# A change to a kernel

A Trainium2 kernel in Tile. Each change is traced through the code before it is run; then its result is given, and at the end why.

## The inputs

From the reference program:

~~~python
D_MODEL = 1024
BATCH = 1
SEQ = 512
DEPTH = 2
N_MIXERS = 2
EPS = 1e-6
HYENA_ORDER = 2
HYENA_EMB_DIM = 33
HYENA_BANDS = (HYENA_EMB_DIM - 1) // 2
HYENA_FILTER_HIDDEN = 64
HYENA_SHORT_CONV = 3
HYENA_FAST_DECAY_PCT = 0.3
HYENA_SLOW_DECAY_PCT = 1.5
HYENA_DECAY_TARGET = 1e-2
HYENA_N_DIRS = 2
MLA_HEADS = 8
QK_NOPE = 128
QK_ROPE = 64
V_HEAD = 128
Q_LORA = 256
KV_LORA = 128
ROPE_THETA = 10000.0
Q_BLOCK = 128
SOFTMAX_SCALE = 1.0 / math.sqrt(QK_NOPE + QK_ROPE)
N_EXPERTS = 16
EXPERT_FF = 1024
EC_CAPACITY_FACTOR = 2
kernel_name = 'hybrid_hyena_mla_ecmoe_encoder'
~~~

The reference program's inputs, by name, type and shape:

~~~text
x: float32 [1, 512, 1024]
c: float32 [1, 1024]
positions: int32 [1, 512]
ada_w: float32 [2, 1024, 6144]
ada_b: float32 [2, 6144]
norm_mix_g: float32 [2, 1024]
norm_ffn_g: float32 [2, 1024]
hy_w_in: float32 [1, 1024, 3072]
hy_b_in: float32 [1, 3072]
hy_conv_w: float32 [1, 3, 3072]
hy_conv_b: float32 [1, 3072]
hy_f_w1: float32 [1, 33, 64]
hy_f_b1: float32 [1, 64]
hy_f_w2: float32 [1, 64, 64]
hy_f_b2: float32 [1, 64]
hy_f_w3: float32 [1, 64, 2048]
hy_f_freq: float32 [1, 64]
hy_f_bias: float32 [1, 1, 1024]
hy_w_out: float32 [1, 1024, 1024]
hy_b_out: float32 [1, 1024]
mla_w_in: float32 [1, 1024, 448]
mla_q_norm_g: float32 [1, 256]
mla_w_qb: float32 [1, 256, 1536]
mla_kv_norm_g: float32 [1, 128]
mla_w_kvb: float32 [1, 128, 2048]
mla_w_out: float32 [1, 1024, 1024]
moe_w_router: float32 [2, 1024, 16]
moe_w_gate: float32 [2, 16, 1024, 1024]
moe_w_up: float32 [2, 16, 1024, 1024]
moe_w_down: float32 [2, 16, 1024, 1024]
final_norm_g: float32 [1024]
~~~

## The kernel

This version passes the check below. Parts that the changes do not touch are left out, as marked.

~~~python
import math
from contextlib import ExitStack
import concourse.bass as bass
import concourse.tile as tile
from concourse import mybir
from concourse.masks import make_identity
FT = mybir.dt.float32
FR = mybir.dt.float32r
BF16 = mybir.dt.bfloat16
I32 = mybir.dt.int32
U32 = mybir.dt.uint32
AF = mybir.ActivationFunctionType
OP = mybir.AluOpType
AX = mybir.AxisListType
P = 128
D = 1024
T = 512
NC = T // P
KD = D // P
HL = 512
EPS = 1e-6
NE = 16
CAP = 64
FF = 1024
HEADS = 8
SM_SCALE = 1.0 / math.sqrt(192.0)
TWO_PI = 2.0 * math.pi
MAGIC = 12582912.0
PI_A = 6.28125
PI_B = TWO_PI - PI_A
def build(tc, ins, out, dbg=None):
    nc = tc.nc
    ctx = ExitStack()
    with ctx:
        _build(ctx, tc, nc, ins, out, dbg)
def _build(ctx, tc, nc, I, out, dbg):
    V, S, G, TE = nc.vector, nc.scalar, nc.gpsimd, nc.tensor
    per = ctx.enter_context(tc.tile_pool(name="per", bufs=1))
    big = ctx.enter_context(tc.tile_pool(name="big", bufs=17))
    med = ctx.enter_context(tc.tile_pool(name="med", bufs=4))
    t2p = ctx.enter_context(tc.tile_pool(name="t2p", bufs=13))
    sm = ctx.enter_context(tc.tile_pool(name="sm", bufs=1))
    psp = ctx.enter_context(tc.tile_pool(name="psp", bufs=8, space=bass.MemoryType.PSUM))
    def slot(shape, name, dt=FT):
        return big.tile(shape, dt, name=name, tag="S")
    def t2(name, shape=None, dt=FT):
        return t2p.tile(shape or [P, HL], dt, name=name, tag="t2")
    def t4(shape, name):
        return med.tile(shape, FT, name=name, tag="t4")
    def bank(name="bk"):
        return psp.tile([P, HL], FT, name=name, tag="bk")
    def tap(name, ap):
        if dbg and name in dbg:
            nc.sync.dma_start(dbg[name], ap)
    def dram(name):
        return I[name]
    TT = V.tensor_tensor
    load = nc.sync.dma_start
    def split(hi, lo, src):
        S.copy(hi, src)
        TT(lo, src, hi.bitcast(FT), op=OP.subtract)
    def mm3(ps, terms):
        n = len(terms)
        for i, (ah, al, bh, bl) in enumerate(terms):
            TE.matmul(ps, ah, bh, start=(i == 0), stop=False)
            TE.matmul(ps, ah, bl, start=False, stop=False)
            TE.matmul(ps, al, bh, start=False, stop=(i == n - 1))
    def dview(name):
        return dram(name)[0].rearrange("(p o) -> p o", o=1)
    zf = t2("zf")
    load(zf[0:33, :], dram("k_zf"))
    wf = sm.tile([64, 3, 64], FT, name="wf")
    load(wf[0:33, 0, :], dram("hy_f_w1")[0])
    fb = sm.tile([P, 3], FT, name="fb")
# ... lines 75 to 94 left out
    def ada_load(l, g, k):
        w_v = dram("ada_w")[l].rearrange("(k p) n -> p k n", p=P)
        w = slot([P, 2048], "ada_w")
        load(w, w_v[:, k, g * 2048:(g + 1) * 2048])
        ada_q.append((l, g, k, w))
    dl = slot([P, D], "dl")
    load(dl, dram("k_delta").rearrange("(o n) -> o n", o=1).to_broadcast([P, D]))
    tq = sm.tile([P, 4], FT, name="tq")
    load(tq, dram("k_tq"))
    ada_load(0, 0, 0)
    fbias = per.tile([P, D], FT, name="fbias", tag="gbc")
    load(fbias[0:1], dram("hy_f_bias")[0])
    x_sb = per.tile([P, NC, D], FT, name="x_sb")
# ... lines 108 to 111 left out
    pos_i = sm.tile([4, P], I32, name="pos_i")
# ... lines 113 to 122 left out
    wrs = per.tile([P, 2, KD, NE], FT, name="wrs")
    ivf = sm.tile([P, 32], FT, name="ivf")
    Cm, Sm, IC, IS = (dft[:, i] for i in range(4))
    def late_loads():
        load(dft[:, 2:4], dram("k_dft")[2:4].rearrange("s r q m -> q s r m"))
        for l in range(2):
            load(wrs[:, l], dram("moe_w_router")[l].rearrange("(k p) e -> p k e", p=P))
        load(ivf, dram("k_invf").rearrange("(o n) -> o n", o=1).to_broadcast([P, 32]))
    ident = per.tile([P, P], FT, name="ident")
    make_identity(nc, ident)
    half = per.tile([P, NC], FT, name="half")
    V.memset(half, -0.5)
    iota1 = per.tile([P, CAP], FT, name="iota1")
    G.iota(iota1, pattern=[[1, CAP]], base=1, channel_multiplier=0, allow_small_or_imprecise_dtypes=True)
    ones = per.tile([P, P], FT, name="ones")
    V.memset(ones, 1.0)
    ones_b = per.tile([P, P], BF16, name="ones_b")
    V.memset(ones_b, 1.0)
    tri0 = t2("tri0", [P, P])
    G.iota(tri0, pattern=[[1, P]], base=0, channel_multiplier=-1, allow_small_or_imprecise_dtypes=True)
    tri_b = per.tile([P, P], BF16, name="tri_b")
    V.tensor_scalar(tri_b, tri0, 0.0, None, op0=OP.is_ge)
    sel16 = per.tile([P, NE], FT, name="sel16")
# ... lines 146 to 148 left out
    cols1 = per.tile([P, 120], FT, name="cols1")
    cols2 = per.tile([P, 43], FT, name="cols2")
    ab = per.tile([P, 96], FT, name="ab")
    pos_c = per.tile([P, NC], FT, name="pos_c")
# ... lines 153 to 157 left out
    gq = cols2[:, 40:42]
    gkv = cols2[:, 42:43]
    csr = per.tile([P, KD, 32], FT, name="csr")
    mods = {}
    def ada_step():
        l, g, k, w = ada_q.pop(0)
        if k == 0:
            ada_acc[l, g] = bank("ada")
        acc = ada_acc[l, g]
        for j in range(4):
            TE.matmul(acc[32 * j:32 * j + 32, :], csr[:, k, :], w[:, j * HL:(j + 1) * HL],
                      start=(k == 0), stop=(k == KD - 1))
        if k == KD - 1:
            row = t2("adarow")
            S.copy(row, acc)
            return lambda: ada_cols(l, g, row)
        return None
    def ada_cols(l, g, row):
        pt = bank("adat")
        for i in range(4):
            TE.transpose(pt[:, i * P:(i + 1) * P], row[:, i * P:(i + 1) * P], ident)
        col = per.tile([P, 4, 4], FT, name=f"mod{l}{g}")
        o = l * 48 + g * 16
        V.tensor_add(col, pt.rearrange("p (i j x) -> p j i x", i=4, x=32)[:, :, :, 0],
                     ab[:, o:o + 16].rearrange("p (j i) -> p j i", i=4))
        mods[l, g] = col.rearrange("p j i -> p (j i)")
    def bcast_cols(col8):
        dst = per.tile([P, D], FT, name="gbc", tag="gbc")
        for h in range(2):
            pb = bank("bc")
            for i in range(4):
                k = h * 4 + i
                dg = sm.tile([P, P], FT, name="dgp", tag="dgp", bufs=2)
                V.tensor_scalar(dg, ident, col8[:, k:k + 1], None, op0=OP.mult)
                TE.matmul(pb[:, i * P:(i + 1) * P], ones, dg, start=True, stop=True)
            S.copy(dst[:, h * HL:(h + 1) * HL], pb)
        return dst
    def scale_cols(col8, g, name):
        a = per.tile([P, KD], FT, name=name)
        V.scalar_tensor_tensor(a, col8, 1.0, g, op0=OP.add, op1=OP.mult)
        return a
    def rstd_of(src, n, width, name, late=False):
        ss = sm.tile([P, n], FT, name=name + "_ss")
        for c in range(n):
            scr = t2("scr").bitcast(BF16)
            S.activation(scr[:, 0:width], src(c), AF.Square, accum_out=ss[:, c:c + 1])
        def fin():
            r = sm.tile([P, n], FT, name=name + "_r")
            V.tensor_scalar(r, ss, 1.0 / width, EPS, op0=OP.mult, op1=OP.add)
            G.tensor_tensor(r, r, half[:, 0:n], op=OP.pow)
            return r
        return fin if late else fin()
    def diags(r, n):
        dg = t2("dg", [P, 4, P])
        for c in range(n):
            V.tensor_scalar(dg[:, c, :], ident, r[:, c:c + 1], None, op0=OP.mult)
        return dg
    def normed(r):
        xh = [slot([P, 2, D], "xh") for _ in range(2)]
        for c in range(NC):
            S.activation(xh[c // 2][:, c % 2, :], x_sb[:, c, :], AF.Copy, scale=r[:, c:c + 1])
        return xh
    def normed_T(xh):
        xT = [slot([P, 4, T], "xhT") for _ in range(2)]
        for k in range(KD):
            pt = bank("hmt")
            for c in range(NC):
                TE.transpose(pt[:, c * P:(c + 1) * P], xh[c // 2][:, c % 2, k * P:(k + 1) * P], ident)
            (V.tensor_copy if k % 2 else S.copy)(xT[k // 4][:, k % 4, :], pt)
        return xT
    def modulated(xT, A, B):
        hi = [slot([P, 4, T], "hmh", FR) for _ in range(2)]
        lo = [slot([P, 4, T], "hml", FR) for _ in range(2)]
        for k in range(KD):
            x_, h_, l_ = (t[k // 4][:, k % 4, :] for t in (xT, hi, lo))
            S.activation(h_, x_, AF.Identity, scale=A[:, k:k + 1], bias=B[:, k:k + 1])
            full = t2("hmf")
            (G if k in (3, 6) else V).tensor_scalar(full, x_, A[:, k:k + 1], B[:, k:k + 1], op0=OP.mult, op1=OP.add)
            if k:
                TT(*prev, op=OP.subtract)
            prev = (l_, full, h_.bitcast(FT))
        TT(*prev, op=OP.subtract)
        return lambda k: (hi[k // 4][:, k % 4, :], lo[k // 4][:, k % 4, :])
    def reduce_angle(dst, a, shift):
# ... lines 242 to 253 left out
    def f_layer(lhsT, rhs, i, n, dst):
        pb = bank("f")
        TE.matmul(pb[0:n, :], lhsT, rhs, start=True, stop=True)
        ang = t2("fang")
        V.tensor_scalar(ang[0:n], pb[0:n, :], fb[0:n, i:i + 1], fb[0:n, 2:3], op0=OP.add, op1=OP.mult)
        red = t2("fred")
        reduce_angle(red[0:n], ang[0:n], 0.0)
        S.activation(dst[0:n], red[0:n], AF.Sin)
    region = ExitStack()
    ET = mybir.EngineType
    region.enter_context(tc.manual_schedule(engines={ET.DVE, ET.Activation, ET.PE, ET.Pool}))
    h1 = t2("fh")
    f_layer(wf[0:33, 0, :], zf[0:33, :], 0, 64, h1)
    w3h = slot([P, 2048], "w3h", FR)
    w3l = slot([P, 2048], "w3l", FR)
    for h in range(2):
        s_ = slice(h * D, (h + 1) * D)
        S.copy(w3h[:, s_], w3r[:, s_])
        G.tensor_tensor(w3l[:, s_], w3r[:, s_], w3h[:, s_].bitcast(FT), op=OP.subtract)
    h2 = t2("fh")
    f_layer(wf[:, 1:3, :].rearrange("p a f -> p (a f)"), h1[0:64, :], 1, P, h2)
    b = bank()
    TE.transpose(b[:, 128:171], v2[0:43, :], ident[0:43, 0:43])
    V.tensor_copy(cols2, b[:, 128:171])
    hs = t2("fhs", None, FR)
    S.copy(hs, h2)
    TT(hs[64:128], h2[64:128], hs[64:128].bitcast(FT), op=OP.subtract)
    hfb = [[slot([P, 4, HL], f"hfb{d}{h}") for h in range(2)] for d in range(2)]
    decs = {}
    def decay(r):
        decs[r] = t4([P, D], "dec")
        S.activation(decs[r], dl, AF.Exp, scale=tq[:, r:r + 1])
    for r in (0, 2, 1, 3):
        decay(r)
    for r in (0, 2, 1, 3):
        for h in range(2):
            sl = slice(h * HL, (h + 1) * HL)
            pair = []
            for d in range(2):
                pb = bank("f3")
                ws_ = slice(d * D + h * HL, d * D + (h + 1) * HL)
                TE.matmul(pb, hs[:, r * P:(r + 1) * P], w3h[:, ws_], start=True, stop=False)
                TE.matmul(pb, hs[:, r * P:(r + 1) * P], w3l[:, ws_], start=False, stop=True)
                dst = t2("fd") if r % 2 == 0 else hfb[d][h][:, r, :]
                V.tensor_mul(dst, pb, decs[r][:, sl])
# ... lines 299 to 302 left out
            if r % 2 == 0:
                G.tensor_tensor(hfb[0][h][:, r, :], pair[0], pair[1], op=OP.add)
                G.tensor_tensor(hfb[1][h][:, r, :], pair[0], pair[1], op=OP.subtract)
        if r == 2:
            x_rstd = rstd_of(lambda c: x_sb[:, c, :], NC, D, "xn", late=True)
            S.activation(csr, cols2[:, 0:8, None].to_broadcast([P, KD, 32]), AF.Silu)
    r0 = x_rstd()
# ... lines 310 to 318 left out
    w1b = per.tile([P, 24], FT, name="w1b")
    edge = per.tile([P, 24, 2], FT, name="edge")
# ... lines 321 to 326 left out
    NQ = 4
    QW = D // NQ
    def butterflies(b01, b23, dst, eng):
        cp = t2("ecp")
        S.copy(cp, b23)
        sm_, df = t2("bsum", [P, 2, 2, P]), t2("bdif", [P, 2, 2, P])
        TT(sm_.rearrange("p a s n -> p (a s n)"), b01, cp, op=OP.add)
        TT(df.rearrange("p a s n -> p (a s n)"), b01, cp, op=OP.subtract)
        TT(dst[:, 0], sm_[:, 0], sm_[:, 1], op=OP.add)
        TT(dst[:, 1], sm_[:, 0], sm_[:, 1], op=OP.subtract)
        bb, d = df[:, 0], df[:, 1]
        eng(dst[:, 2, 0], bb[:, 0], d[:, 1], op=OP.subtract)
        eng(dst[:, 2, 1], bb[:, 1], d[:, 0], op=OP.add)
        eng(dst[:, 3, 0], bb[:, 0], d[:, 1], op=OP.add)
        eng(dst[:, 3, 1], bb[:, 1], d[:, 0], op=OP.subtract)
    Ks = []
    def filter_chunk(ch, late=False):
        h, o = divmod(ch * P, HL)
        sl = slice(o, o + P)
        if ch % 2 == 0:
            Ks.append(slot([P, 2, 4, 2, P], "K"))
        pbs = [bank("ek") for _ in range(2)]
        for r in range(4):
            rb = (4 - r) % 4
            pc_, ps_ = (pbs[r // 2][:, (r % 2) * 256 + j * P:(r % 2) * 256 + (j + 1) * P] for j in range(2))
            if r % 2 == 0:
                TE.matmul(pc_, Cm[:, r, :], hfb[0][h][:, r, sl], start=True, stop=True)
                TE.matmul(ps_, Sm[:, r, :], hfb[1][h][:, r, sl], start=True, stop=True)
            else:
                TE.matmul(pc_, Cm[:, r, :], hfb[0][h][:, r, sl], start=True, stop=False)
                TE.matmul(pc_, Cm[:, rb, :], hfb[1][h][:, rb, sl], start=False, stop=True)
                TE.matmul(ps_, Sm[:, r, :], hfb[0][h][:, r, sl], start=True, stop=False)
                TE.matmul(ps_, Sn[:, rb, :], hfb[1][h][:, rb, sl], start=False, stop=True)
        tail = lambda K=Ks[-1]: butterflies(pbs[0], pbs[1], K[:, ch % 2], G.tensor_tensor)
        if late:
# ... lines 362 to 369 left out
    PRE = 4
    win_v = dram("hy_w_in")[0].rearrange("(k p) n -> p k n", p=P)
    todo = [(0, g, k) for k in range(KD) for g in (1, 2)] + [(1, 0, k) for k in range(KD)]
    def ada_more(n):
        for _ in range(n):
            if todo:
                ada_load(*todo.pop(0))
    def fill(n):
        for _ in range(n):
            if fins:
                fins.pop(0)()
            if ada_q:
                f = ada_step()
                if f:
                    fins.append(f)
    raws = {}
    order = [(2, 0), (1, 0), (0, 0), (2, 1), (1, 1), (0, 1), (2, 2), (1, 2), (2, 3), (1, 3), (0, 2), (0, 3)]
    def fetch_raw(n):
        while len(raws) < min(n, len(order)):
            o, q = order[len(raws)]
            w = slot([P, KD, QW], "win")
            load(w, win_v[:, :, o * D + q * QW:o * D + (q + 1) * QW])
            raws[o, q] = w
    def split_unit(o, q, i):
        ws = slot([P, 2, KD, P], "wsp", FR)
        src = raws[o, q][:, :, i * P:(i + 1) * P]
        S.copy(ws[:, 0], src)
        G.tensor_tensor(ws[:, 1], src, ws[:, 0].bitcast(FT), op=OP.subtract)
        return ws
    def conv_chunk(ws, cc, dst):
        pb = bank("u")
        mm3(pb, [(ws[:, 0, k], ws[:, 1, k], *hm(k)) for k in range(KD)])
        S.activation(dst, pb, AF.Identity, bias=w1b[:, cc:cc + 1], scale=cw[1][:, cc:cc + 1])
        V.scalar_tensor_tensor(dst[:, 1:T], pb[:, 0:T - 1], cw[0][:, cc:cc + 1], dst[:, 1:T], op0=OP.mult, op1=OP.add)
        V.scalar_tensor_tensor(dst[:, 0:T - 1], pb[:, 1:T], cw[2][:, cc:cc + 1], dst[:, 0:T - 1], op0=OP.mult, op1=OP.add)
        V.tensor_add(dst[:, 0:T:T - 1], dst[:, 0:T:T - 1], edge[:, cc, :])
    def z_T(z):
        pz = bank("pz")
        zv = z.rearrange("p (q r) -> p r q", r=4)
        for r in range(4):
            TE.transpose(pz[:, r * P:(r + 1) * P], zv[:, r, :], ident)
        zt = t2("zt", [P, 4, P])
        S.copy(zt.rearrange("p r n -> p (r n)"), pz)
        return zt
    def z_dft(ch, zt):
        eng = TT if ch >= 7 else G.tensor_tensor
        pbs = [bank("ez") for _ in range(2)]
        for r in range(4):
            for j, M in ((0, Cm), (1, Sm)):
                o = (r % 2) * 256 + j * P
                TE.matmul(pbs[r // 2][:, o:o + P], M[:, r, :], zt[:, r, :], start=True, stop=True)
        Pz = t4([P, 4, 2, P], "Pz")
        butterflies(pbs[0], pbs[1], Pz, TT)
        K = Ks[ch // 2][:, ch % 2]
# ... lines 424 to 427 left out
        TT(md, Pz[:, :, 1], K[:, :, 0], op=OP.mult)
        TT(ma, ma, mb, op=OP.subtract)
        TT(mc, mc, md, op=OP.add)
        for s_, y in ((mb, ma), (md, mc)):
            eng(s_[:, 0::2], y[:, 0::2], y[:, 1::2], op=OP.add)
            eng(s_[:, 1::2], y[:, 0::2], y[:, 1::2], op=OP.subtract)
        Gz = Pz
        for j, s_ in ((0, mb), (1, md)):
            eng(Gz[:, 0, j], s_[:, 0], s_[:, 2], op=OP.add)
            eng(Gz[:, 2, j], s_[:, 0], s_[:, 2], op=OP.subtract)
        eng(Gz[:, 1, 0], mb[:, 1], md[:, 3], op=OP.add)
        eng(Gz[:, 1, 1], md[:, 1], mb[:, 3], op=OP.subtract)
        eng(Gz[:, 3, 0], mb[:, 1], md[:, 3], op=OP.subtract)
        eng(Gz[:, 3, 1], md[:, 1], mb[:, 3], op=OP.add)
        return Gz
    yTs = []
    def inverse(ch, Gz, x0):
        if ch % 2 == 0:
            yTs.append(slot([P, 2, 2, T], "yT", FR))
        py = bank("py")
        for r in range(4):
            for g, M in ((0, IC), (1, IS)):
                TE.matmul(py[:, r * P:(r + 1) * P], Gz[:, r, g], M[:, r, :], start=(g == 0), stop=(g == 1))
        xv = x0.rearrange("p (q r) -> p r q", r=4)
        TT(xv, py.rearrange("p (r q) -> p r q", r=4), xv, op=OP.mult)
        split(yTs[ch // 2][:, ch % 2, 0], yTs[ch // 2][:, ch % 2, 1], x0)
    def add_gated(c, h, pb, g1bc):
        sl = slice(h * HL, (h + 1) * HL)
        tm = t2("tm")
        V.tensor_mul(tm, pb, g1bc[:, sl])
        V.tensor_add(x_sb[:, c, sl], x_sb[:, c, sl], tm)
    class OutProj:
        def __init__(self, w_dram, lhs, lo_eng):
            self.w_v = w_dram.rearrange("(k p) n -> p k n", p=P)
            self.raw, self.ws, self.lhs, self.lo = [], [], lhs, lo_eng
            self.pb = {}
        def fetch(self):
            a = len(self.raw)
            w = slot([P, 2, D], "wo")
            load(w, self.w_v[:, 2 * a:2 * a + 2, :])
            self.raw.append(w)
        def split(self):
            w = self.raw[len(self.ws)]
            h, lo = slot([P, 2, D], "woh", FR), slot([P, 2, D], "wol", FR)
            for i in range(2):
                S.copy(h[:, i], w[:, i])
                (TT if i else self.lo)(lo[:, i], w[:, i], h[:, i].bitcast(FT), op=OP.subtract)
            self.ws.append((h, lo))
        def part(self, c, h, a):
            if (c, h) not in self.pb:
                self.pb[c, h] = bank("po")
            pb = self.pb[c, h]
            wh, wl = self.ws[a]
            cs_, hs_ = slice(c * P, (c + 1) * P), slice(h * HL, (h + 1) * HL)
            for i in range(2):
                k = 2 * a + i
                ah, al = (t[:, cs_] for t in self.lhs(k))
                TE.matmul(pb, ah, wh[:, i, hs_], start=(k == 0), stop=False)
                TE.matmul(pb, ah, wl[:, i, hs_], start=False, stop=False)
                TE.matmul(pb, al, wh[:, i, hs_], start=False, stop=(k == KD - 1))
    CH = [(c, h) for c in range(NC) for h in range(2)]
    class WeightStream:
        def __init__(self, l):
            self.items = [(l, n, e, a) for e in range(NE) for n in ("moe_w_gate", "moe_w_up", "moe_w_down") for a in range(4)]
            self.tiles = []
        def fetch(self, n):
            while len(self.tiles) < min(n, len(self.items)):
                l, name, e, a = self.items[len(self.tiles)]
                src = dram(name)[l, e].rearrange("(k p) n -> p k n", p=P)
                if (e, name) == (NE - 1, "moe_w_down"):
                    w = slot([P, 4, HL], "w")
                    k0 = 4 * (a % 2)
                    load(w, src[:, k0:k0 + 4, (a // 2) * HL:(a // 2 + 1) * HL])
                else:
                    w = slot([P, 2, FF], "w")
                    load(w, src[:, 2 * a:2 * a + 2, :])
                self.tiles.append(w)
        def get(self, e, m):
            self.fetch((e * 3 + m + 1) * 4)
            ts = self.tiles[(e * 3 + m) * 4:(e * 3 + m) * 4 + 4]
            if (e, m) == (NE - 1, 2):
                return lambda k, h: ts[2 * h + k // 4][:, k % 4, :]
            return lambda k, h: ts[k // 2][:, k % 2, h * HL:(h + 1) * HL]
    def moe_prep(l, A2, B2):
        wra = t2("wra", [P, KD, 32])
        V.memset(wra, 0.0)
        TT(wra[:, :, 0:NE], wrs[:, l], A2[:, :, None].to_broadcast([P, KD, NE]), op=OP.mult)
        B2r = t4([P, KD, P], "B2r")
        V.tensor_copy(B2r, B2[:, :, None].to_broadcast([P, KD, P]))
        pbz = bank("rb")
        for k in range(KD):
            TE.matmul(pbz[:, 0:NE], B2r[:, k, :], wrs[:, l, k, :], start=(k == 0), stop=(k == KD - 1))
        rb = sm.tile([P, NE], FT, name="rbias")
        V.tensor_copy(rb, pbz[:, 0:NE])
        return wra, rb
    class Router:
        def __init__(self, l, A2, B2):
            self.l, self.A2, self.B2 = l, A2, B2
            self.wra, self.rb = moe_prep(l, A2, B2)
            self.ss = sm.tile([P, NC, 2], FT, name="xss")
            self.r = sm.tile([P, NC], FT, name="xn_r")
            self.lg = sm.tile([P, NC, NE], FT, name="lgt")
            self.cand, self.sorts = None, []
        def half(self, c, h):
            scr = t2("scr").bitcast(BF16)
            S.activation(scr[:, 0:HL], x_sb[:, c, h * HL:(h + 1) * HL], AF.Square, scale=1.0 / 32.0,
                         accum_out=self.ss[:, c, h:h + 1])
        def chunk(self, c):
            ss, r, lg = self.ss, self.r[:, c:c + 1], self.lg[:, c, :]
            if self.cand is None:
                self.cand = t2("cand")
                self.top = self.cand[0:NE, HL - CAP:HL]
            xT = t4([P, KD, P], "x1T")
            for kh in range(2):
                pt = bank("x1t")
                for i in range(4):
                    k = kh * 4 + i
                    TE.transpose(pt[:, i * P:(i + 1) * P], x_sb[:, c, k * P:(k + 1) * P], ident)
                (V.tensor_copy if kh else S.copy)(xT[:, 4 * kh:4 * kh + 4, :], pt.rearrange("p (i q) -> p i q", i=4))
            V.scalar_tensor_tensor(r, ss[:, c, 0:1], EPS, ss[:, c, 1:2], op0=OP.add, op1=OP.add)
            G.tensor_tensor(r, r, half[:, 0:1], op=OP.pow)
            pl = bank("lg")
            for rr in range(2):
                for j in range(4):
                    TE.matmul(pl[32 * j:32 * j + 32, 0:P], self.wra[:, rr * 4 + j, :], xT[:, rr * 4 + j, :],
                              start=(rr == 0), stop=(rr == 1))
            part = t2("lpart", [P, P])
            V.tensor_copy(part, pl[:, 0:P])
            TE.matmul(pl[:, P:P + NE], part, sel16, start=True, stop=True)
            V.scalar_tensor_tensor(lg, pl[:, P:P + NE], r, self.rb, op0=OP.mult, op1=OP.add)
            mx = sm.tile([P, 3], FT, name="lmx", tag="lmx", bufs=2)
            V.tensor_reduce(out=mx[:, 0:1], in_=lg, op=OP.max, axis=AX.X)
# ... lines 560 to 562 left out
            V.tensor_scalar(lg, lg, mx[:, 2:3], None, op0=OP.mult)
            TE.transpose(pl[0:NE, 2 * P:3 * P], lg, ident)
            o = (0, P, 2 * P + CAP, 0)[c]
            n = CAP if c else 0
            cand = self.cand[0:NE, o:o + n + P]
            V.tensor_copy(cand[:, n:], pl[0:NE, 2 * P:3 * P])
            o = (P, 2 * P + CAP, 0, HL - CAP)[c]
            self.sorts.append((self.cand[0:NE, o:o + CAP], cand))
        def sort(self):
            dst, cand = self.sorts.pop(0)
            for i in range(0, CAP, 8):
                V.max(out=dst[:, i:i + 8], in_=cand)
                if i + 8 < CAP:
                    V.match_replace(out=cand, in_to_replace=dst[:, i:i + 8], in_values=cand, imm_value=-1.0)
    def moe(rt, g2, ws, early, on_half, on_chunk):
        A2, B2, r, lg = rt.A2, rt.B2, rt.r, rt.lg
        pf = bank("pf")
        TE.transpose(pf[:, HL - NE:HL], rt.top[:, CAP - 1:CAP].to_broadcast([NE, P]), ident[0:NE, 0:NE])
        thr = pf[:, None, HL - NE:HL].to_broadcast([P, NC, NE])
        m2 = sm.tile([P, 2, NC, NE], BF16, name="m2")
        TT(m2[:, 0], lg, thr, op=OP.is_gt)
        TT(m2[:, 1], lg, thr, op=OP.is_equal)
        pv = pf[:, 0:2 * NC * NE].rearrange("p (s c e) -> p s c e", s=2, c=NC)
        TE.matmul(pv, tri_b, m2, start=True, stop=False)
        for c in range(1, NC):
            TE.matmul(pv[:, :, c:], ones_b, m2[:, :, 0:NC - c], start=False, stop=False)
        for c in range(NC):
            TE.matmul(pv[:, 1], ones_b, m2[:, 0, c:c + 1].to_broadcast([P, NC, NE]), start=False, stop=(c == NC - 1))
        sv2 = sm.tile([P, 2, NC, NE], FT, name="sv2")
# ... lines 592 to 596 left out
        def hots(dst, pr, f):
            for e in range(2):
                for c in range(NC):
                    V.tensor_scalar(dst[:, c, e, :], iota1, sv[:, c, 2 * pr + e:2 * pr + e + 1], f(c, 2 * pr + e),
                                    op0=OP.is_equal, op1=OP.mult)
            return dst
        def gather_hots(pr):
            return hots(t2("ohT", [P, NC, 2, CAP]), pr, lambda c, e: r[:, c:c + 1])
        def gather(q, ohT):
            pg = bank("pg")
            for c in range(NC):
                for kh in range(2):
                    TE.matmul(pg[64 * kh:64 * kh + 64, :], ohT[:, c, q, :], x_sb[:, c, kh * HL:(kh + 1) * HL],
                              start=(c == 0), stop=(c == NC - 1))
            xg = t2("xg")
            S.copy(xg[:, 0:256], pg[:, 0:256])
            V.tensor_copy(xg[:, 256:512], pg[:, 256:512])
            pt = bank("pgt")
            for i in range(4):
                TE.transpose(pt[:, i * P:(i + 1) * P], xg[:, i * P:(i + 1) * P], ident)
            xs = t2("xs", [P, KD, CAP])
            for i in range(4):
                for kh in range(2):
                    k, o = 4 * kh + i, i * P + 64 * kh
                    if kh:
                        V.tensor_scalar(xs[:, k, :], pt[:, o:o + 64], A2[:, k:k + 1], B2[:, k:k + 1], op0=OP.mult, op1=OP.add)
                    else:
                        S.activation(xs[:, k, :], pt[:, o:o + 64], AF.Identity, bias=B2[:, k:k + 1], scale=A2[:, k:k + 1])
            return xs
        def scatter_hots(pr):
            og = t4([P, NC, 4, CAP], "og")
            last = pr + 1 == NE // 2
            hots(og[:, :, 0:4:2] if last else og[:, :, 0:2], pr, lambda c, e: lg[:, c, e:e + 1])
# ... lines 630 to 635 left out
            for o0 in starts:
                po = bank("oh")
                for c in range(NC):
                    TE.transpose(po[:, c * P:(c + 1) * P], og[:, c, o0:o0 + 2].rearrange("p e s -> p (e s)"), ident)
                o = t2("oh")
                S.copy(o, po)
                oh.append(o)
            return oh
# ... lines 644 to 657 left out
        def hid_T(sg):
            ph = bank("ph")
            for i in range(4):
                TE.transpose(ph[:, i * P:(i + 1) * P], sg[:, i * P:(i + 1) * P], ident)
            hT = t2("hT", [P, 4, 2, CAP])
            S.copy(hT.rearrange("p i f c -> p (i f c)"), ph)
            return hT
        def down(e, q, hT, pye):
            wd = ws.get(e, 2)
            alone = e >= NE - 2
            kd = [(k, dh) for k in range(KD) for dh in range(2)]
            if alone:
                kd.sort(key=lambda t: (t[1], t[0]) if e == NE - 1 else (t[0] // 2, t[1], t[0]))
            for k, dh in kd:
                f, i = divmod(k, 4)
                po = 64 * (k % 2 if alone else q ^ dh)
                TE.matmul(pye[dh][po:po + 64, :], hT[:, i, f, :], wd(k, dh),
                          start=(k < 1 + alone), stop=(k > KD - 2 - alone))
        def scatter(pye, oh, last=None):
# ... lines 677 to 685 left out
            def scaled(dh):
                yes[dh] = t2("ye")
                V.tensor_mul(yes[dh], pye[dh], gb[0][:, dh * HL:(dh + 1) * HL])
            scaled(0)
            if not last:
                scaled(1)
            for c, dh in cd:
                if len(yes) < 2 and c == 2:
                    scaled(1)
                pb = bank("sc")
                TE.matmul(pb, oh[dh][:, c * P:(c + 1) * P], yes[dh], start=True, stop=True)
                sl = slice(dh * HL, (dh + 1) * HL)
                V.tensor_add(dst[c // 2][:, c % 2, sl], src[c // 2][:, c % 2, sl], pb)
                if last:
# ... lines 700 to 702 left out
        for pr in range(NE // 2):
# ... lines 704 to 725 left out
            ss = sm.tile([P, NC, 2], FT, name="xs2", tag="xs2", bufs=2)
            def lastc(c, dh):
                scr = t2("scr").bitcast(BF16)
                S.activation(scr[:, 0:HL], x_sb[:, c, dh * HL:(dh + 1) * HL], AF.Square, scale=1.0 / 32.0,
                             accum_out=ss[:, c, dh:dh + 1])
                if not dh:
                    on_half(c)
                else:
                    r = sm.tile([P, 1], FT, name="xr", tag="xr", bufs=4)
                    V.scalar_tensor_tensor(r, ss[:, c, 0:1], EPS, ss[:, c, 1:2], op0=OP.add, op1=OP.add)
                    G.tensor_tensor(r, r, half[:, 0:1], op=OP.pow)
                    on_chunk(c, r)
# ... lines 738 to 747 left out
    while ada_q:
        f = ada_step()
    t_ = filter_chunk(2, late=True)
    f()
    A1 = scale_cols(mods[0, 0][:, 8:16], gmix[0], "A1")
    t3_ = filter_chunk(3, late=True)
    hm = modulated(xT, A1, mods[0, 0][:, 0:8])
    t_()
# ... lines 756 to 761 left out
    def do_T(ch):
        zts[ch] = z_T(cvs.pop(ch))
    def do_dft(ch):
        Gzs[ch] = z_dft(ch, zts.pop(ch))
    def do_inv(ch):
        inverse(ch, Gzs.pop(ch), x0s.pop(ch))
    for ch in range(PRE, KD):
        tasks.append((ch - PRE, filter_chunk, ch))
    raw_pos = {k: i for i, k in enumerate(order)}
    for u, (o, q, i) in enumerate(units):
# ... lines 772 to 795 left out
        if u == 22:
            op0.split()
    op0.split()
    op0.fetch()
    op0.fetch()
# ... lines 801 to 805 left out
    g1bc = bcast_cols(mods[0, 1][:, 0:8])
    bo = t4([P, D], "bo")
    load(bo, dram("hy_b_out").to_broadcast([P, D]))
    A2 = scale_cols(mods[0, 2][:, 0:8], gffn[0], "A2")
# ... lines 810 to 813 left out
    for _, f, ch in tasks[:-1]:
        f(ch)
    op0.split()
    for c, h in CH[:4]:
        op0.part(c, h, 1)
    tasks[-1][1](tasks[-1][2])
    op0.split()
    V.tensor_mul(bo, bo, g1bc)
    for c in range(NC):
# ... lines 823 to 838 left out
    rt.chunk(NC - 1)
    for _ in range(2):
        rt.sort()
    tap("x1", x_sb)
    m10 = mods[1, 0]
    A1b = scale_cols(m10[:, 8:16], gmix[1], "A1b")
    win_s, wqs, xhs = [], [], []
    rots = []
    todo += [(1, g, k) for g in (1, 2) for k in range(KD)]
    def mla_early():
        stream0.fetch(16 * 12)
        raw = []
        for a in range(2):
            w = slot([P, 4, 448], "mwin")
            load(w, dram("mla_w_in")[0].rearrange("(k p) n -> p k n", p=P)[:, 4 * a:4 * a + 4, :])
            raw.append(w)
        ang = t2("ang", [P, NC, 32])
        for c in range(NC):
            V.tensor_scalar(ang[:, c, :], ivf, pos_c[:, c:c + 1], None, op0=OP.mult)
        angf = ang.rearrange("p c f -> p (c f)")
        rot = t2("rot", [P, 2, NC, 32])
        rots.extend((rot[:, 0], rot[:, 1]))
        for dst, sh in ((rot[:, 0], 0.0), (rot[:, 1], math.pi / 2)):
            df = dst.rearrange("p c f -> p (c f)")
            reduce_angle(df, angf, sh)
            S.activation(df, df, AF.Sin)
        raws.update(enumerate(raw))
    def mla_half(c):
        if c < NC - 1:
            return
        for a in range(2):
            w, h, lo = raws[a], slot([P, 4, 448], "mwh", FR), slot([P, 4, 448], "mwl", FR)
            for i in range(0, 4, 2):
                S.copy(h[:, i:i + 2], w[:, i:i + 2])
                (TT if i else G.tensor_tensor)(lo[:, i:i + 2], w[:, i:i + 2], h[:, i:i + 2].bitcast(FT), op=OP.subtract)
            win_s.append((h, lo))
    def mla_chunk(c, r):
        if c % 2 == 0:
            xhs.append(slot([P, 2, D], "xh"))
        xh = xhs[-1][:, c % 2, :]
        S.activation(xh[:, 0:HL], x_sb[:, c, 0:HL], AF.Copy, scale=r)
        V.tensor_scalar(xh[:, HL:], x_sb[:, c, HL:], r, None, op0=OP.mult)
    moe(rt, mods[0, 2][:, 8:16], stream0, mla_early, mla_half, mla_chunk)
    tap("x2", x_sb)
    sn, co = rots
    ada_more(4)
    wkv = slot([P, 2048], "mwkv")
    load(wkv, dram("mla_w_kvb")[0])
    for a in range(2):
        w = slot([P, 1536], "mwq")
        load(w, dram("mla_w_qb")[0][a * P:(a + 1) * P, :])
        wqs.append(w)
    xT = [slot([P, 4, T], "xhT") for _ in range(2)]
    for c in range(NC):
        for kh in range(2):
            pt = bank("hmt")
            for i in range(4):
                k = 4 * kh + i
                TE.transpose(pt[:, i * P:(i + 1) * P], xhs[c // 2][:, c % 2, k * P:(k + 1) * P], ident)
            (V.tensor_copy if kh else S.copy)(xT[kh][:, :, c * P:(c + 1) * P], pt.rearrange("p (i q) -> p i q", i=4))
    fill(2)
    hm = modulated(xT, A1b, m10[:, 0:8])
    fill(1)
    a_sb = slot([P, NC, 448], "a_sb")
    lat = slot([P, 3, T], "lat")
    vt = [slot([P, 2, D], "vt") for _ in range(2)]
    qps = [slot([P, 4, T], "qps", FR) for _ in range(2)]
    wv_v = wkv.rearrange("p (h s x) -> p h s x", h=8, s=2)[:, :, 1, :]
    kr = t2("kr", [P, NC, 2, 2, 32])
    qds, dgs = {}, {}
    def rope(dst, src, n, c):
        cb_ = co[:, c, None, None, :].to_broadcast([P, n, 2, 32])
        sb_ = sn[:, c, None, None, :].to_broadcast([P, n, 2, 32])
        tc_, ts_ = t2("rc", [P, HL // 64, 2, 32]), t2("rs", [P, HL // 64, 2, 32])
        TT(tc_[:, 0:n], src, cb_, op=OP.mult)
        TT(ts_[:, 0:n], src, sb_, op=OP.mult)
        TT(dst[:, :, 0], tc_[:, 0:n, 0], ts_[:, 0:n, 1], op=OP.subtract)
        TT(dst[:, :, 1], tc_[:, 0:n, 1], ts_[:, 0:n, 0], op=OP.add)
    def a_chunk(c):
        pb = bank("a")
        mm3(pb[:, 0:448], [(*(t[:, c * P:(c + 1) * P] for t in hm(k)), *(t[:, k % 4, :] for t in win_s[k // 4])) for k in range(KD)])
        S.copy(a_sb[:, c, :], pb[:, 0:448])
        st = sm.tile([P, 2], FT, name="lst", tag="lst", bufs=2)
        scr = t2("scr").bitcast(BF16)
        S.activation(scr[:, 0:256], a_sb[:, c, 0:256], AF.Square, scale=1.0 / 16.0, accum_out=st[:, 0:1])
        S.activation(scr[:, 0:128], a_sb[:, c, 256:384], AF.Square, scale=1.0 / 16.0, accum_out=st[:, 1:2])
        V.tensor_scalar(st[:, 0:1], st[:, 0:1], EPS, None, op0=OP.add)
        V.tensor_scalar(st[:, 1:2], st[:, 1:2], 2.0, EPS, op0=OP.mult, op1=OP.add)
        G.tensor_tensor(st, st, half[:, 0:2], op=OP.pow)
        dg = t2("dg", [P, 2, P])
        for i in range(2):
            V.tensor_scalar(dg[:, i, :], ident, st[:, i:i + 1], None, op0=OP.mult)
        dgs[c] = dg
        rope(kr[:, c, 0:1], a_sb[:, c, 384:448].rearrange("p (n s f) -> p n s f", n=1, s=2), 1, c)
        V.tensor_copy(kr[:, c, 1], kr[:, c, 0])
    def lat_chunk(c):
        pt = bank("lat")
        for i in range(3):
            TE.matmul(pt[:, i * P:(i + 1) * P], a_sb[:, c, i * P:(i + 1) * P], dgs[c][:, i // 2, :], start=True, stop=True)
        for i in range(3):
            V.tensor_scalar(lat[:, i, c * P:(c + 1) * P], pt[:, i * P:(i + 1) * P], (gq[:, 0:1], gq[:, 1:2], gkv)[i], None, op0=OP.mult)
    def v_chunk(c):
        for h in range(2):
            pb = bank("v")
            TE.matmul(pb.rearrange("p (h x) -> p h x", x=P), lat[:, 2, c * P:(c + 1) * P], wv_v[:, 4 * h:4 * h + 4, :], start=True, stop=True)
            S.copy(vt[c // 2][:, c % 2, h * HL:(h + 1) * HL], pb)
    def qpe_chunk(c):
        pb = bank("qpe")
        for k in range(2):
            pe_v = wqs[k].rearrange("p (h x) -> p h x", x=192)[:, :, 128:192]
            TE.matmul(pb.rearrange("p (h x) -> p h x", x=64), lat[:, k, c * P:(c + 1) * P], pe_v, start=(k == 0), stop=(k == 1))
        qr = t2("qr", [P, 8, 2, 32])
        rope(qr, pb.rearrange("p (n s f) -> p n s f", s=2, f=32), 8, c)
        qd = t4([P, 8, 2, 64], "qd")
        S.copy(qd, qr.rearrange("p n s f -> p n (s f)")[:, :, None, :].to_broadcast([P, 8, 2, 64]))
        qds[c] = qd
    def qpe_T(c):
        for g in range(2):
            pt = bank("qpt")
            for i in range(4):
                TE.transpose(pt[:, i * P:(i + 1) * P], qds[c][:, 4 * g + i].rearrange("p a f -> p (a f)"), ident)
            dst = qps[g][:, :, c * P:(c + 1) * P]
            pv = pt.rearrange("p (i q) -> p i q", i=4)
            S.copy(dst, pv)
            TT(dst[64:128], pv[64:128], dst[64:128].bitcast(FT), op=OP.subtract)
    a_chunk(0)
    ada_more(2)
    fill(1)
    a_chunk(1)
    junk = sm.tile([P, 1], FT, name="junk")
    S.activation(junk, half[:, 0:1], AF.Exp)
    lat_chunk(0)
    a_chunk(2)
    lat_chunk(1)
    v_chunk(0)
    a_chunk(3)
    lat_chunk(2)
    qpe_chunk(0)
    v_chunk(1)
    qpe_chunk(1)
    lat_chunk(3)
    fill(1)
    v_chunk(2)
    qpe_chunk(2)
    v_chunk(3)
    fill(1)
    qpe_chunk(3)
    def head_qk(hd):
        res = []
        pb = bank("qn")
        for k in range(2):
            TE.matmul(pb, wqs[k][:, hd * 192:hd * 192 + 128], lat[:, k, :], start=(k == 0), stop=(k == 1))
        res.append(pb)
        pb = bank("kn")
        TE.matmul(pb, wkv[:, hd * 256:hd * 256 + 128], lat[:, 2, :], start=True, stop=True)
        res.append(pb)
        out_ = []
        for pb in res:
            h, lo = t2("qkh", None, FR), t2("qkl", None, FR)
            split(h, lo, pb)
            out_ += [h, lo]
        return out_
    hqk = {0: head_qk(0)}
    qpe_T(0)
    qpe_T(1)
    pk = bank("kpe")
    for c in range(NC):
        TE.transpose(pk[:, c * P:(c + 1) * P], kr[:, c].rearrange("p n s f -> p (n s f)"), ident)
    kph, kpl = t2("kph", None, FR), t2("kpl", None, FR)
    split(kph, kpl, pk)
    qpe_T(2)
    qpe_T(3)
    fill(1)
    oT = []
    op1 = OutProj(dram("mla_w_out")[0], lambda k: (oT[k // 2][:, k % 2, 0], oT[k // 2][:, k % 2, 1]), G.tensor_tensor)
    stream1 = WeightStream(1)
    pTs = {}
    LOOK = 2
    def scores(i):
        hd, qc = divmod(i, NC)
        qs = slice(qc * P, (qc + 1) * P)
        qh, ql, kh, kl = hqk[hd]
        pb = bank("s")
        qp = qps[hd // 4][:, hd % 4, qs]
        TE.matmul(pb, qh[:, qs], kh, start=True, stop=False)
        TE.matmul(pb, qh[:, qs], kl, start=False, stop=False)
        TE.matmul(pb, ql[:, qs], kh, start=False, stop=False)
        TE.matmul(pb, qp, kph, start=False, stop=False)
        TE.matmul(pb, qp, kpl, start=False, stop=True)
        st = sm.tile([P, 3], FT, name="st", bufs=4)
        V.tensor_reduce(out=st[:, 0:1], in_=pb, op=OP.max, axis=AX.X)
        V.tensor_scalar(st[:, 0:1], st[:, 0:1], -SM_SCALE, None, op0=OP.mult)
        pe = t2("pe")
        S.activation(pe, pb, AF.Exp, scale=SM_SCALE, bias=st[:, 0:1], accum_out=st[:, 1:2])
        V.reciprocal(st[:, 2:3], st[:, 1:2])
        V.tensor_scalar(pe, pe, st[:, 2:3], None, op0=OP.mult)
        return pe
    def probs_T(i, pe):
        hd, qc = divmod(i, NC)
        if qc == 0:
            pTs[hd] = slot([P, NC, T], "pT")
        pt = bank("pt")
        for kc in range(NC):
            TE.transpose(pt[:, kc * P:(kc + 1) * P], pe[:, kc * P:(kc + 1) * P], ident)
        V.tensor_copy(pTs[hd][:, :, qc * P:(qc + 1) * P], pt.rearrange("p (i q) -> p i q", i=4))
    def values(hd):
        po = bank("o")
        for kc in range(NC):
            TE.matmul(po, vt[kc // 2][:, kc % 2, hd * P:(hd + 1) * P], pTs[hd][:, kc, :], start=(kc == 0), stop=(kc == NC - 1))
        if hd % 2 == 0:
            oT.append(slot([P, 2, 2, T], "oT", FR))
        split(oT[-1][:, hd % 2, 0], oT[-1][:, hd % 2, 1], po)
    pes = {}
    n = HEADS * NC
    for i in range(n + LOOK + 1):
        if i < n:
            if i % NC == 2 and i // NC + 1 < HEADS:
                hqk[i // NC + 1] = head_qk(i // NC + 1)
            ada_more(1)
            fill(1)
            pes[i] = scores(i)
        if i in (18, 27, 29):
            op1.fetch()
        if i in (19, 28, 30):
            op1.split()
        if i == 22:
            m11, m12 = mods[1, 1], mods[1, 2]
            A2b = scale_cols(m12[:, 0:8], gffn[1], "A2b")
            B2b = m11[:, 8:16]
            g1bc = bcast_cols(m11[:, 0:8])
            rt = Router(1, A2b, B2b)
        if i >= n:
            op1.part(*CH[i - n], 0)
        j = i - LOOK
        if 0 <= j < n:
            probs_T(j, pes.pop(j))
        j -= 1
        if j >= 0 and j % NC == NC - 1:
            if j == n - 1:
                for c, h in CH[LOOK + 1:4]:
                    op1.part(c, h, 0)
                for c, h in CH[:4]:
                    op1.part(c, h, 1)
            values(j // NC)
    op1.fetch()
    op1.split()
    for c, h in CH[:4]:
        op1.part(c, h, 2)
    for c, h in CH:
        for a in range(3 if (c, h) in CH[:4] else 0, 4):
            op1.part(c, h, a)
            if c > 1 and (h, a) == (0, 0):
                rt.chunk(c - 1)
                rt.sort()
        add_gated(c, h, op1.pb[c, h], g1bc)
        rt.half(c, h)
        if (c, h) == (1, 0):
            rt.chunk(0)
        if c == 1 and h:
            stream1.fetch(12)
    rt.chunk(NC - 1)
    for _ in range(2):
        rt.sort()
    tap("x3", x_sb)
    fgs = []
    o_v = out[0].rearrange("(c p) d -> p c d", p=P)
    def out_early():
        fg = t4([P, D], "fg")
        load(fg[0:1], dram("final_norm_g").rearrange("(o n) -> o n", o=1))
        for h in range(2):
            sl = slice(h * HL, (h + 1) * HL)
            pb = bank("fg")
            TE.matmul(pb, ones[0:1, :], fg[0:1, sl], start=True, stop=True)
            S.copy(fg[:, sl], pb)
        fgs.append(fg)
    def out_half(c):
        if c < 2:
            G.tensor_tensor(x_sb[:, c, 0:HL], x_sb[:, c, 0:HL], fgs[0][:, 0:HL], op=OP.mult)
    def out_chunk(c, r):
        for h in range(2):
            sl = slice(h * HL, (h + 1) * HL)
            if h == 0 and c < 2:
                S.activation(x_sb[:, c, sl], x_sb[:, c, sl], AF.Copy, scale=r)
            else:
                V.scalar_tensor_tensor(x_sb[:, c, sl], x_sb[:, c, sl], r, fgs[0][:, sl], op0=OP.mult, op1=OP.mult)
            load(o_v[:, c, sl], x_sb[:, c, sl])
    moe(rt, m12[:, 8:16], stream1, out_early, out_half, out_chunk)
def shape_constants():
    import numpy as np
    f32 = np.float32
    L = T
    th = math.pi * (2 * np.arange(P) + 1) / 1024.0
    n = 4 * np.arange(P)[None, :] + np.arange(4)[:, None]
    angle = n[:, :, None] * th[None, None, :]
    fwd_c, fwd_s = np.cos(angle), np.sin(angle)
    inv_c = np.swapaxes(fwd_c, 1, 2) / 512.0
    inv_s = np.swapaxes(fwd_s, 1, 2) / 512.0
    k_dft = np.stack([fwd_c, fwd_s, inv_c, inv_s]).astype(f32)
    t = np.linspace(0.0, 1.0, L, dtype=f32)
    w = f32(2.0 * math.pi) * np.arange(L, dtype=f32) / f32(L)
    f = np.linspace(1e-4, 15.0, 16, dtype=f32)
    a = f[None, :] * w[:, None]
    z = np.concatenate([t[:, None], np.cos(a), -np.sin(a)], axis=-1).astype(f32)
    order = n.reshape(-1)
    k_zf = np.ascontiguousarray(z[order].T)
    lo = math.log(1e-2) / 0.3
    hi = math.log(1e-2) / 1.5
    k_delta = np.abs(np.linspace(lo, hi, D, dtype=f32))
    k_tq = np.ascontiguousarray(-t[n].T)
    k_invf = (f32(10000.0) ** (-np.arange(0, 64, 2, dtype=f32) / f32(64))).astype(f32)
    return {"k_dft": k_dft, "k_zf": k_zf, "k_delta": k_delta, "k_tq": k_tq, "k_invf": k_invf}
_INS = ['x', 'c', 'positions', 'ada_w', 'ada_b', 'norm_mix_g', 'norm_ffn_g', 'hy_w_in', 'hy_b_in', 'hy_conv_w',
# ... lines 1151 to 1153 left out
def kernel(**inputs):
# ... lines 1155 to 1161 left out
    for name, a in data.items():
        arrays[f"in_{name}"] = a
        handles[name] = nc.dram_tensor(f"in_{name}", a.shape, mybir.dt.from_np(a.dtype), kind="ExternalInput").ap()
    o = nc.dram_tensor("out_0", (1, T, D), FT, kind="ExternalOutput").ap()
# ... lines 1166 to 1170 left out
~~~

## The check

Each version is built for the chip and then run in the instruction-level simulator with its race detector on. The run must end, and the outputs must be finite and agree with the reference within bounds. A version can fail by a data race, a semaphore race, a deadlock, NaN or inf, wrong values, a read of memory that it has not written, or a refusal by the build. The simulator fills memory that was never written with NaN and refuses most reads of bytes that still belong to an earlier tile. Tile gives a tile its slot at its first write; tiles of one tag take their slots in the order in which the code first writes them, while other ready work may be reordered; a deadlock over slots is found when the kernel is built. The race detector takes semaphore waits and drains, with what follows from them, as order. Queue order serves between TensorE's matmuls and transposes, except in the row-tile case below; on another engine it does not order a compute instruction's write after an earlier compute instruction's read, whatever the distance. It also counts as data races, when nothing orders them, two engines on one PSUM bank and 32-partition quadrant, reads included; two matmuls from different row tiles of one tiling mode into one bank and quadrant; and two Pool instructions in which different Q7 cores both read or both write the same 16 partitions, the cores being counted from each operand's start partition. A wait on an engine's compute instruction covers its earlier compute instructions. Most reads of SBUF or PSUM bytes last written under another tensor's name are refused, padding included.

## Change 1, to the kernel above

~~~diff
--- before.py
+++ after.py
@@ -901,7 +901,7 @@
     fill(1)
     a_sb = slot([P, NC, 448], "a_sb")
     lat = slot([P, 3, T], "lat")
-    vt = [slot([P, 2, D], "vt") for _ in range(2)]
+    lt = slot([P, 2, NC, P], "lt", FR)
     qps = [slot([P, 4, T], "qps", FR) for _ in range(2)]
     wv_v = wkv.rearrange("p (h s x) -> p h s x", h=8, s=2)[:, :, 1, :]
     kr = t2("kr", [P, NC, 2, 2, 32])
@@ -929,6 +929,9 @@
         for i in range(2):
             V.tensor_scalar(dg[:, i, :], ident, st[:, i:i + 1], None, op0=OP.mult)
         dgs[c] = dg
+        ckv = a_sb[:, c, 256:384]
+        S.activation(lt[:, 0, c], ckv, AF.Copy, scale=st[:, 1:2])
+        V.scalar_tensor_tensor(lt[:, 1, c], ckv, st[:, 1:2], lt[:, 0, c].bitcast(FT), op0=OP.mult, op1=OP.subtract)
         rope(kr[:, c, 0:1], a_sb[:, c, 384:448].rearrange("p (n s f) -> p n s f", n=1, s=2), 1, c)
         V.tensor_copy(kr[:, c, 1], kr[:, c, 0])
     def lat_chunk(c):
@@ -937,11 +940,6 @@
             TE.matmul(pt[:, i * P:(i + 1) * P], a_sb[:, c, i * P:(i + 1) * P], dgs[c][:, i // 2, :], start=True, stop=True)
         for i in range(3):
             V.tensor_scalar(lat[:, i, c * P:(c + 1) * P], pt[:, i * P:(i + 1) * P], (gq[:, 0:1], gq[:, 1:2], gkv)[i], None, op0=OP.mult)
-    def v_chunk(c):
-        for h in range(2):
-            pb = bank("v")
-            TE.matmul(pb.rearrange("p (h x) -> p h x", x=P), lat[:, 2, c * P:(c + 1) * P], wv_v[:, 4 * h:4 * h + 4, :], start=True, stop=True)
-            S.copy(vt[c // 2][:, c % 2, h * HL:(h + 1) * HL], pb)
     def qpe_chunk(c):
         pb = bank("qpe")
         for k in range(2):
@@ -970,17 +968,13 @@
     lat_chunk(0)
     a_chunk(2)
     lat_chunk(1)
-    v_chunk(0)
     a_chunk(3)
     lat_chunk(2)
     qpe_chunk(0)
-    v_chunk(1)
     qpe_chunk(1)
     lat_chunk(3)
     fill(1)
-    v_chunk(2)
     qpe_chunk(2)
-    v_chunk(3)
     fill(1)
     qpe_chunk(3)
     def head_qk(hd):
@@ -1036,15 +1030,19 @@
     def probs_T(i, pe):
         hd, qc = divmod(i, NC)
         if qc == 0:
-            pTs[hd] = slot([P, NC, T], "pT")
+            pTs[hd] = [slot([P, NC, T], "pT", FR) for _ in range(2)]
         pt = bank("pt")
         for kc in range(NC):
             TE.transpose(pt[:, kc * P:(kc + 1) * P], pe[:, kc * P:(kc + 1) * P], ident)
-        V.tensor_copy(pTs[hd][:, :, qc * P:(qc + 1) * P], pt.rearrange("p (i q) -> p i q", i=4))
+        split(*(t[:, :, qc * P:(qc + 1) * P] for t in pTs[hd]), pt.rearrange("p (i q) -> p i q", i=4))
     def values(hd):
+        pl = bank("ol")
+        ph, pw = pTs[hd]
+        mm3(pl, [(lt[:, 0, kc], lt[:, 1, kc], ph[:, kc], pw[:, kc]) for kc in range(NC)])
+        ol = t2("ol")
+        S.activation(ol, pl, AF.Copy, scale=gkv)
         po = bank("o")
-        for kc in range(NC):
-            TE.matmul(po, vt[kc // 2][:, kc % 2, hd * P:(hd + 1) * P], pTs[hd][:, kc, :], start=(kc == 0), stop=(kc == NC - 1))
+        TE.matmul(po, wv_v[:, hd], ol, start=True, stop=True)
         if hd % 2 == 0:
             oT.append(slot([P, 2, 2, T], "oT", FR))
         split(oT[-1][:, hd % 2, 0], oT[-1][:, hd % 2, 1], po)
@@ -1069,10 +1067,7 @@
             rt = Router(1, A2b, B2b)
         if i >= n:
             op1.part(*CH[i - n], 0)
-        j = i - LOOK
-        if 0 <= j < n:
-            probs_T(j, pes.pop(j))
-        j -= 1
+        j = i - LOOK - 1
         if j >= 0 and j % NC == NC - 1:
             if j == n - 1:
                 for c, h in CH[LOOK + 1:4]:
@@ -1080,6 +1075,9 @@
                 for c, h in CH[:4]:
                     op1.part(c, h, 1)
             values(j // NC)
+        j += 1
+        if 0 <= j < n:
+            probs_T(j, pes.pop(j))
     op1.fetch()
     op1.split()
     for c, h in CH[:4]:
~~~

### Trace

1. Hunks in order.
- H1: two "S" slots `vt` become one slot `lt` [P,2,NC,P] FR, 4 KiB per partition.
- H2: `a_chunk` writes `lt[:,0,c]` on ScalarE and `lt[:,1,c]` on VectorE from `a_sb[:, c, 256:384]` and `st[:,1:2]`.
- H3, H4: `v_chunk` and its four calls go, eight "v" banks fewer.
- H5: `pTs[hd]` becomes two FR "S" slots filled by `split`. `values` takes bank "ol", a t2 tile `ol` and bank "o", and reads `wv_v[:, hd]`.
- H6, H7: `values` now precedes `probs_T` within a trip.

2. Algebra. Before: v[t,x] = Σ_l lat2[l,t]·Wv[l,x] with lat2 = ckv·rstd·gkv, and po[x,q] = Σ_t v[t,x]·pT[t,q]. After: `mm3` has lhsT `lt[:,·,kc]` [token, latent] and rhs `ph[:, kc]` [token, 512], so pl[l,q] = Σ_t ckv[t,l]·rstd[t]·pT[t,q]. `gkv` is per latent partition, as in `lat_chunk`, where `pt` holds the latent on partitions. `wv_v[:, hd]` is [128 latent, 128], columns hd·256+128 onward, and po[x,q] = Σ_l Wv[l,x]·ol[l,q]. The product is the same, and `st[:,1]` is the scale that `dg[:,1]` carried for i//2 = 1.

3. Precision. `mm3` keeps hi·hi, hi·lo and lo·hi and drops lo·lo. The low part of `lt` is ckv·st minus `lt[:,0,c].bitcast(FT)`, which is the remainder of the stored high part. The last matmul is FT by FT. No precision loss of note.

4. Writers before readers. `lt[:,·,c]` is written for c = 0..3 by the four `a_chunk` calls, all ahead of the attention loop. `a_sb[:, c, :]` is written by `S.copy` and `st` by the pow on Pool before the new reads, which Tile orders by data dependence. `st` has bufs=2: chunk 2 takes chunk 0's slot after its readers, all inside `a_chunk(0)`. All operands are in SBUF and start at partition 0. `split` reads PSUM on ScalarE and VectorE only, with one PSUM input in the TT. The TT reads `hi`, so it follows the copy and the two engines do not meet on bank "pt". Both `pT` tiles are covered by qc = 0..3.

5. Order of `values` and `probs_T`, LOOK = 2. At i=2, j=-1 then 0: `probs_T(0)`. At i=5: `probs_T(3)`. At i=6: j=3 gives `values(0)`, then `probs_T(4)` opens head 1. At i=33: `probs_T(31)`. At i=34: j=31 gives `values(7)`, and j=32 is skipped. Every head is complete before `values`. Because `values(hd)` precedes the next head's first write, only one `pT` pair is live at a time.

6. Do "S" slots (bufs=17) suffice up to i=30? Held throughout: `lt`, `wkv` (now until `values(7)`), `lat` and two `wqs` (until `head_qk(7)` at i=26), two `qps`, two `pT`: 9.
- i=18/19: `oT0`, `oT1` (values(2) at i=14), then raw, woh and wol bring 14. `oT2` comes at i=22.
- `ada_w` loads: 16 are queued and 6 are issued before the loop. The rest go one per trip, consumed by `fill(1)`, and end near i=10.
- i=27: `lat` and `wqs` are free. Held are lt, wkv, qps1, 2 pT, oT0–2, ws0 (2) = 10, since `qps0` is freed after scores(15). Correcting the i=22 count gives 8+3+2 = 13.
- i=28: ws1 gives 12. i=30: ws2 gives 14, plus one raw tile in passing = 15, and `oT3` at values(6) gives 15.
- After the loop `pT`, `lt`, `wkv` and `qps` are free.
The old code held 2 vt and up to 2 pT plus `wkv` until i=26. The new one holds lt, 2 pT and `wkv`, which is at most one more late. In `a_chunk`, `lt` arrives earlier: hm (4), win_s (4), a_sb, wkv, wqs (2), lt, lat and ada tiles (2 to 3) make about 17. Before the loop 4+2 loads and `fill` counts leave the queue at: earlier entry unknown, +4, −2, −1, +2, −1. With an empty start that is 2 pending at `a_chunk(1)`, plus `lat` gives 15+... recount: 4+4+1+1+2+1+1 = 14, +2 or 3 = 17 at most. The old code had 2 vt there from `v_chunk(0)`, before `a_chunk(3)` frees hm and win_s, so its peak was one higher. The slots close.

7. Do PSUM banks (tag "bk", bufs=8) suffice at the tail? `op1.part` holds its bank until `add_gated` after the loop.
- i=32: po(CH0) is taken, then `probs_T(30)` takes and frees "pt".
- i=33: po(CH1), then `probs_T(31)`.
- i=34: po(CH2), then `CH[3:4]` gives po(CH3): 4 held. `values(7)` needs "ol" and then "o", 6 at most.
The ada accumulators ended by about i=20. In mid-loop: ada 1, qn and kn 2, s, pt, ol, o = 7, each freed by readers that need no later bank. No cycle arises.

`op1.part(c,h,0)` reads `oT0` and `op1.part(c,h,1)` reads `oT1`, both written long before.

8. t2 slots (bufs=13). Long-lived in the loop at i=6: `kph`, `kpl` = 2. `head_qk(hd+1)` at i%4 = 2 adds 4 while `hqk[hd]` (4) is read until scores at i%4 = 3: 10. The `pe` tiles at i=6: pe4 and pe5 are pending and pe6 is new, giving 13.
- Old order: `probs_T(4)` freed pe4 before `values`, which needed no t2 tile.
- New order at i=6: `values(0)` asks for `ol` with kph, kpl, hqk0?, hqk1, hqk2, pe4–6 considered. hqk0 was freed at scores(3). hqk1 is read by scores(7), and hqk2 was written at i=6. The count is 2+4+4+3 = 13, so `ol` is the fourteenth.
- `rot` and `kr` are freed before the loop, so the 13 stand without them.

9. What can free a slot before `ol`? pe4 is released by the transposes of `probs_T(4)`, now written after `values(0)`. hqk1 is released by scores(7), whose matmuls also come later in the code. The line `tc.manual_schedule(engines={ET.DVE, ET.Activation, ET.PE, ET.Pool})` fixes code order on these engines, and no `region.close()` appears in the printed lines, though it may lie in those left out.
- Under that order the PE queue runs mm3 into "ol", `TE.matmul(po, wv_v[:, hd], ol)`, then the transposes of pe4. The matmul waits for `ol`, `ol` waits for a t2 slot, and the slot waits for the transposes queued behind the matmul. The Trainium skill's page "PSUM — Partial Sum Buffer" states that matmuls start in program order, and "TensorE: Matmul & The Clock Gate" states that a transpose is a matmul.
- If the region were closed, the transposes of pe4 could be hoisted, since they write a new bank. The order of first writes in tag "bk" then binds: "pt" of `probs_T(4)` is first written after "o" of `values(0)`, and "o" needs `ol`. Bank "s" of scores(7) also follows "o". The cycle holds in both cases.

10. Weighing. The arithmetic, operands, S slots and banks close. The t2 pool is full with 13 tiles at i=6, and every release depends on a bank first written after "o", which depends on `ol`. This cycle is certain on every schedule and is expected to be found at build time as a slot deadlock.

Verdict before the run: it deadlocks (chance of passing: 6 in 100).

### Result

The version deadlocked.

~~~text
DeadlockException: Deadlock detected!
Tile dgp_6316 (needed by I-6317, InstTensorScalarPtr from kernel.py::191) is waiting for a slot of tag 'dgp' (without tag= or offset=, a tile's tag is its name) of pool 'sm' (bufs=2); all of that tag's slots are held by dgp_6310, dgp_6313.
Tile ol_5826 (needed by I-5827, InstActivation from kernel.py::1043) is waiting for a slot of tag 't2' of pool 't2p' (bufs=13); all of that tag's slots are held by kph_5582, kpl_5583, pe_5744, pe_5770, pe_5809, qkh_5659, qkh_5663, qkh_5786, qkh_5790, qkl_5660, qkl_5664, qkl_5787, qkl_5791.
If the tiles on a line above must be live at the same time, raise bufs= for their tag or give some of them another tag.
  line 1164, in kernel: with tile.TileContext(nc) as tc:
~~~

## Trying a fix

Steps 8 to 10 found this: `ol_5826` is the fourteenth tile of `t2` (bufs=13) at i=6, behind three `pe`, eight `qkh`/`qkl`, `kph` and `kpl`. The `dgp` line is downstream: its matmuls follow in the bank order. `ol` needs another tag.

~~~diff
--- before.py
+++ after.py
@@ -1040,5 +1040,5 @@
         ph, pw = pTs[hd]
         mm3(pl, [(lt[:, 0, kc], lt[:, 1, kc], ph[:, kc], pw[:, kc]) for kc in range(NC)])
-        ol = t2("ol")
+        ol = t4([P, HL], "ol")
         S.activation(ol, pl, AF.Copy, scale=gkv)
         po = bank("o")
~~~

The four `t4` slots held `qd` tiles that `qpe_T` has released; in the loop only `B2r` at i=22 joins `ol`. So `values` finishes, `pt` follows and `pe` is released. At i=22 `wra`, and at i=26 `pe26`, still want a fourteenth `t2` slot, but the transposes that free it need neither. The S count after i=6, at most about 17, was never reached in the failed run and is the main remaining risk. Chance of passing: 84 in 100.

The patched version passed the check.

The pass confirms that `ol` in "t4" breaks the cycle, and that the "S" slots and banks suffice; the patched version was not run on a chip. It cures the fault and keeps the whole change, at the price of one "t4" slot. The forecasts for `wra` and `pe26` silently assume that `manual_schedule` has ended by i=22, on lines left out. The sentence that `ol` needs another tag was too strict: with `ol` left in "t2", `bufs=15` for `t2p` would by count cover i=6, i=22 and i=26, its space untested.

## Why change 1 failed

A tile keeps its slot until its last use finishes, and tiles of one tag are first written in code order; the second is one of the check's rules. With a tag full, a new tile is safe where some release can run without it. The original kernel was as full at i=6, but its `values` took no "t2" tile and `probs_T(4)` ran first.

On a chip. The build stops while the instructions are being ordered, so no program exists and nothing reaches a chip.

The trace in hindsight. Steps 8 and 9 decided it, and their count and bank order hold.

Step 6 has two false counts. "bring 14" at i=18/19: `qps[0]` is free after `scores(15)`, so 8+2+3 = 13. "The old code had 2 vt there from `v_chunk(0)`": `v_chunk(0)` writes only `vt[0]`, and `vt[1]` is first written in `v_chunk(2)`, after `a_chunk(3)`. One `vt` stands against `lt`, so the peaks are equal.

Step 7 is false where it says of the mid-loop banks "each freed by readers that need no later bank": at i=6 bank "ol" is freed by `S.activation(ol, pl, ...)`, whose "t2" slot waits for bank "pt" or "s", both first written later. The number of banks was sufficient.

The `ada_w` counts rested on left-out lines, as did the extent of `manual_schedule`, for which step 9 covered both cases. The patched version suggests that it is not in force at i=22. There `wra` finds "t2" full, and in fixed code order its memset would hold back the `B2r` copy, the `pbz` matmuls and so the transposes of `probs_T(20)`.

To carry over. When a change adds a tile to a shared tag, or moves one ahead of the step that frees tiles of that tag, count the live tiles at that first write against `bufs`, in a loop on the fullest trip. If the tag is full, check whether any release can run without the new tile, given the first-write order of the other tags and any fixed order on the engines.
